# A change to a kernel

A Trainium2 kernel in raw Bass. Each change is traced through the code before it is run; then its result is given, and at the end why.

## The inputs

From the reference program:

~~~python
D_MODEL = 1024
BATCH = 1
SEQ = 256
DEPTH = 2
D_MIX = D_MODEL
N_GROUPS = 4
GROUP_WIDTH = D_MIX // N_GROUPS
HEAD_DIM = 64
N_HEADS_GROUP = GROUP_WIDTH // HEAD_DIM
CONF_KERNEL = 31
SHORT_KERNEL = 3
FFN_KERNEL = 3
D_FF = 2816
BLOCK_Q = 128
RET_CHUNK = 128
ROPE_BASE = 10000.0
NORM_EPS = 1e-6
N_IN_SLICES = 12
D_IN = N_IN_SLICES * GROUP_WIDTH
DEPTH_2 = 1
GRID_W = 64
CTX_LEN = 256
NH_M = 4
DQK_M = D_MODEL // 8
DV_M = D_MODEL // 4
MLSTM_CHUNK = 128
NH_D = 8
DH_D = D_MODEL // 16
Q_BLOCK = 128
N_EXPERTS = 32
TOP_K = 4
D_FF_2 = D_MODEL
SWIGLU_LIMIT = 7.0
SWIGLU_ALPHA = 1.702
EXPERT_BLOCK = 128
SPLIT_SIZES = (NH_M * DQK_M, NH_M * DQK_M, NH_M * DV_M, 4 * NH_M, NH_M * DV_M,
               NH_D * 2 * DH_D, NH_D * 2 * DH_D, NH_D * 2 * DH_D, D_MODEL, D_MODEL)
IN_COLS = sum(SPLIT_SIZES)
_drawn_inputs = setup_inputs
def setup_inputs(seed=0):
    out = dict(first_inputs(seed))
    for name, value in second_inputs(seed + 1).items():
        if name != "x":
            out[name + "_2"] = value
    return out
def setup_inputs(seed=0):
    import zlib
    import numpy as np
    out = dict(_drawn_inputs(seed))
    spreads = {}
    factors = {'conf_ln_b': 4.476,
     'ctx_2': 2.887,
     'ada_b_2': 4.112,
     'norm1_g_2': 8.0,
     'norm2_g_2': 6.953,
     'mlstm_gate_b_2': 2.72,
     'mlstm_norm_g_2': 8.0,
     'diff_lambda_2': 8.0,
     'diff_norm_g_2': 8.0,
     'router_b_2': 8.0,
     'exp_b1_2': 28.921,
     'exp_b2_2': 64.0,
     'final_norm_g_2': 8.979}
    for name, (base, spread) in spreads.items():
        noise = np.random.default_rng([zlib.crc32(name.encode()), seed]).standard_normal(out[name].shape)
        drawn = base * np.exp(spread * noise) if base else spread * noise
        out[name] = jnp.asarray(drawn.astype(out[name].dtype))
    for name, factor in factors.items():
        out[name] = (out[name] * factor).astype(out[name].dtype)
    return out
~~~

## The kernel

This version passes the check below. Parts that the changes do not touch are left out, as marked.

~~~python
from contextlib import ExitStack
import numpy as np
import concourse.bass as bass
from concourse import mybir
F32 = mybir.dt.float32
F32R = mybir.dt.float32r
ALU = mybir.AluOpType
ACT = mybir.ActivationFunctionType
AX = mybir.AxisListType.X
P = 128
T = 256
TT = T // P
D = 1024
KC = D // P
DEPTH = 2
GW = 256
HD = 64
NH = GW // HD
# ... lines 19 to 26 left out
XHAT_AT = 2526
CAT_AT = XHAT_AT + 2 * 2048
HALF = 2048
# ... lines 30 to 33 left out
UNIT = 1024
# ... lines 35 to 53 left out
def shape_constants():
    c = np.zeros((P, N_CONST), np.float32)
    def put(name, a):
        at, n = CONSTS[name]
        c[:, at:at + n] = np.asarray(a, np.float32).reshape(P, n)
    i = np.arange(P)
    put("ident", np.eye(P))
    put("ones", np.ones((P, P)))
    put("suffix", i[:, None] >= i[None, :])
    strict = (i[:, None] < i[None, :]).astype(np.float32)
    mask = np.concatenate([strict, np.ones((P, P)), strict], axis=1)
    put("sb_mask", mask)
    put("sb_neg", np.where(mask > 0, 0.0, -1e30))
    log_gamma = np.log1p(-np.exp2(-5.0 - np.arange(NH)))
# ... lines 68 to 72 left out
        decay.append(np.concatenate([diag, full, diag], axis=1) * SCALE)
    put("ret_decay", np.stack(decay, axis=1))
    inv = (np.float32(10000.0) ** (-np.arange(0, HD, 2, dtype=np.float32) / np.float32(HD))).astype(np.float32)
    pos = (i[:, None] + P * np.arange(TT)[None, :]).astype(np.float32)
    ang = (pos[:, :, None] * inv[None, None, :]).astype(np.float32)
    cos, sin = np.cos(ang), np.sin(ang)
    put("ret_cos", np.tile(np.concatenate([cos, cos], -1)[:, :, None, :], (1, 1, NH, 1)))
    put("ret_sin", np.tile(np.concatenate([-sin, sin], -1)[:, :, None, :], (1, 1, NH, 1)))
# ... lines 81 to 84 left out
LAYER_SLOTS += [("down", 5)]
assert 2 * len(LAYER_SLOTS) % RING == 0
LAYER_ROUNDS = 2 * len(LAYER_SLOTS) // RING
# ... lines 88 to 94 stand in the diff
    kind, g = LAYER_SLOTS[slot]
    if kind == "down":
        return ("D", 3) if n == len(UNITS) - 1 else None
    return ({"in": "s", "up": "U"}[kind], 2 * g + j // 2) if j % 2 else None
PASSES = [(0, 0), (0, 1), (1, 0)]
# ... lines 100 to 114 left out
ST = 2 * TT
S = ST * P
NHD, DHD = 8, 64
N_EXP, TOP_K = 32, 4
CAP = 64
PAIRS = N_EXP // 2
W_IN2_COLS = dict(mq=0, mk=512, mv=1024, gates=2048, mo=2064, dq=3088, dk=4112, dv=5136, pa=6160, pb=7184)
LAM_INIT = 0.2
LIMIT, ALPHA = 7.0, 1.702
# ... lines 124 to 130 stand in the diff
def shape_constants2():
    c = np.zeros((P, N_CONST2), np.float32)
    def put(name, a):
        at, n = CONSTS2[name]
        c[:, at:at + n] = np.asarray(a, np.float32).reshape(P, n)
    i = np.arange(P)
    d = i % DHD
    nf = DHD // 4
    inv = (np.float32(10000.0) ** (-np.arange(nf, dtype=np.float32) / np.float32(nf))).astype(np.float32)
    tok = np.arange(T)
# ... lines 141 to 143 left out
    put("rope_cos", np.cos(ang))
    put("rope_sin", np.where(first[:, None], -np.sin(ang), np.sin(ang)))
    partner = np.where(first, i + nf, i - nf)
    put("partner", partner[:, None] == i[None, :])
# ... lines 148 to 154 stand in the diff
B2_SLOTS += [("mv", 0), ("ada", 8), ("ada", 9), ("mv", 1), ("ada", 10), ("ada", 11), ("mo", 0), ("mo", 1)]
B2_SLOTS += [(k, g) for g in (0, 1) for k in ("dv", "dq", "dk")]
# ... lines 157 to 161 left out
for _n, (_kind, _s) in enumerate(B2_SLOTS):
# ... lines 163 to 178 left out
            ITEM_UNIT[_kind, _tiles * _s + _i] = ITEM_UNIT[_kind, _tiles * (_s + 1) - 1]
B2_BANKS = []
# ... lines 181 to 187 stand in the diff
B2_BANKS += [("ada", 10, 2), ("ada", 11, 0)] + [("mo", i, 4 + i) for i in range(4)]
B2_BANKS += [("mR", 10, 1), ("mR", 11, 2), ("MR", 0, 3)]
# ... lines 190 to 197 left out
B2_BANKS += _heads_banks()
for _g in (0, 1):
    B2_BANKS += [("dv", 4 * _g + i, i) for i in range(4)]
    if _g == 0:
        B2_BANKS += [("AT", i, 4 + i) for i in range(4)]
    B2_BANKS += [("dq", 4 * _g, 4), ("dk", 4 * _g, 5), ("rot", 4 * _g, 4)]
    for _h in range(4 * _g, 4 * _g + 4):
        B2_BANKS += [("S", 4 * _h + i, i) for i in range(4)]
        B2_BANKS += [("dq", _h + 1, 4), ("dk", _h + 1, 5)] if _h % 4 < 3 else []
        B2_BANKS += [("PT", 2 * _h, 7), ("PT", 2 * _h + 1, 6)]
        B2_BANKS += [("rot", _h + 1, 4)] if _h % 4 < 3 else []
        B2_BANKS += [("O", _h, 5)]
for _g in (0, 1):
    B2_BANKS += [("pa", 2 * _g, 4), ("pa", 2 * _g + 1, 5), ("pb", 2 * _g, 6), ("pb", 2 * _g + 1, 7)]
    B2_BANKS += [("BT", i, i) for i in range(4)] if _g == 0 else []
    B2_BANKS += [("wa", 2 * _g, 0), ("wa", 2 * _g + 1, 1), ("wb", 2 * _g, 2), ("wb", 2 * _g + 1, 3)]
B2_BANKS += [("Y", i, 4 + i) for i in range(4)]
B2_BANKS += [("R", i, i) for i in range(4)]
B2_BANKS += [("L", 0, 4), ("PC", 0, 5), ("CN", 0, 6), ("gT", 0, 7)]
B2_BANKS += [("YM", i, i) for i in range(4)]
MOE_BANKS = [("G", 0, 4), ("G", 1, 5), ("GLU", 0, 6), ("LIN", 0, 7), ("GLU", 1, 4), ("LIN", 1, 5),
             ("ST", 0, 6), ("AT2", 0, 7), ("OUT", 0, 4), ("OUT", 1, 5), ("AT2", 1, 6)]
PAIR_SLOTS = [("w1", x, q) for q in range(4) for x in (0, 1)] + [("w2", x, q) for q in range(2) for x in (0, 1)]
PLACE_OF_HALF = {s: i for i, s in enumerate((5, 6, 7, 8, 9, 10, 11, 3, 4, 0, 1, 2))}
PAIR_RING = 6
PACKED_KINDS = [slot for slot in B2_SLOTS if slot[0] not in ("ada", "wa", "wb", "wo")]
# ... lines 224 to 230 left out
B2_WHERE, B2_FILLS = bank_rounds(B2_BANKS)
# ... lines 232 to 241 left out
def build_program(nc, w, out):
    with ExitStack() as ctx:
        def sb(name, n, p=P):
            return ctx.enter_context(nc.sbuf_tensor(name, [p, n], F32))
# ... lines 246 to 256 stand in the diff
        work = sb("work", WORK)
        offset = [0]
# ... lines 259 to 312 left out
        def extra(n, *shape):
            at = extra_at[0]
            extra_at[0] += n
            assert extra_at[0] <= CAT_AT + 1024 + 4096
            return shaped(work[:, at:at + n], shape)
# ... lines 318 to 322 left out
        def at(start, n, *shape):
            assert start + n <= WORK
            return shaped(work[:, start:start + n], shape)
# ... lines 326 to 333 stand in the diff
            a, n = CONSTS2[name]
            return const2[:, a:a + n]
        flatten = lambda v: v.rearrange("p a b -> p (a b)")
        low, mid = 0, XHAT_AT + TT * D
# ... lines 338 to 344 stand in the diff
        m_v = at(high, ST * NHM * 258, ST, NHM, 258)
        m_kT = at(high + 4128, NHM * S, NHM, S)
# ... lines 347 to 350 left out
        decay = [at(low, 2 * ST * T, 2, ST * T), at(XHAT_AT, 2 * ST * T, 2, ST * T)]
# ... lines 352 to 354 left out
        d_kT = at(high, 4 * S, 4, S)
        d_v = at(high + 2048, ST * 512, ST, 512)
# ... lines 357 to 360 left out
        probs = at(low, 2048, 2, 2, S)
        b_row = xhat
        squares = at(low, 2 * D)
        b_outT = at(high, KC * T, KC, T)
        gate_a, gate_bb = at(low, 1024), at(low + 1024, 1024)
# ... lines 366 to 372 left out
        pick = at(mid + 1024, TT * P, TT, P)
# ... lines 374 to 377 left out
        actT = at(low, KC * P, KC, P)
        pick_e = at(low + 1024, P)
        gT = at(low + 1152, T)
# ... lines 381 to 394 left out
        passes = ctx.enter_context(nc.sbuf_tensor("passes", [P, 1], mybir.dt.int32))
        small = sb("small", 944)
# ... lines 397 to 405 left out
        gates = tiny(64, ST, 16)
        f_neg, f_abs, f_min, log_f = (tiny(32, ST * 2, 4) for _ in range(4))
        g_sub = tiny(32, ST, 8)
# ... lines 409 to 419 left out
        filled = [sem(f"bank{b}_filled") for b in range(8)]
        evacuated = [sem(f"bank{b}_evacuated") for b in range(8)]
        half_loaded = [sem(f"half_slot{s}_loaded") for s in range(RING)]
        expert_loaded = [sem(f"expert_slot{s}_loaded") for s in range(PAIR_RING)]
        hT_high_ready, w_high_ready, w_split, unit_used, product_ready, ff_high_ready, c_loaded = (
            sem(n) for n in ("hT_high_ready", "weights_high_ready", "weights_split", "unit_used", "ff_product_ready",
                             "ff_high_ready", "c_loaded"))
        slot_free = sem("slot_free")
        const_loaded, x_loaded, mix_par_loaded, ffn_par_loaded = (
            sem(n) for n in ("const_loaded", "x_loaded", "mix_par_loaded", "ffn_par_loaded"))
        zeros_ready, tables_loaded = sem("zeros_ready"), sem("tables_loaded")
        x_ready = sem("x_ready")
        act_step, dve_step = sem("act_step"), sem("dve_step")
        rms_ready, xhat_tile_ready, xhat_ready = (sem(n) for n in ("rms_ready", "xhat_tile_ready", "xhat_ready"))
        x_tile_ready, head_rms_ready = sem("x_tile_ready"), sem("head_rms_ready")
        sb_abs, sb_log, sb_soft, sb_arg, sb_attn = (
            sem(n) for n in ("sb_abs_ready", "sb_log_ready", "sb_soft_ready", "sb_arg_ready", "sb_attn_ready"))
        rq_ready, rk_ready, ret_var_ready, ret_std_ready, ret_ready = (
            sem(n) for n in ("rq_ready", "rk_ready", "ret_var_ready", "ret_std_ready", "ret_ready"))
        conf_ready, conf_sq_ready, conf_normed, conf_cat = (
            sem(n) for n in ("conf_conv_ready", "conf_sq_ready", "conf_normed", "conf_cat_ready"))
        sc_cat = sem("sc_cat_ready")
        tap_ready, silu_ready, ff_ready = (sem(n) for n in ("first_tap_ready", "silu_ready", "ff_ready"))
        out_stored = sem("out_stored")
        names = ("early_loaded ctx_loaded g_bias_loaded norm_row_loaded late_loaded siluc_ready scale1_ready ctx_hat_ready "
# ... lines 445 to 447 left out
        (early_loaded, ctx_loaded, g_bias_loaded, norm_row_loaded, late_loaded, siluc_ready, scale1_ready, ctx_hat_ready,
         gate_abs_ready, gate_log_ready, gate_ready, cummax_ready, m_neg_ready, decay_exp_ready,
         h_ready, h_normed, lam_sum_ready, lam_exp_ready, qk_ready, row_max_ready, probs_ready,
         attn_ready, b_normed, y_ready) = (sem(n) for n in names)
        pairs_step, mask_ready, exp_ready, gates_ready, passes_ready = (
            sem(n) for n in ("pairs_step", "chosen_ready", "exp_ready", "expert_gates_ready", "passes_ready"))
        b1_zeroed, picks_ready, sig_ready, hidden_ready, combined, out_ready = (
            sem(n) for n in ("b1_rows_zeroed", "picks_ready", "glu_sigmoid_ready", "hidden_ready", "pair_combined",
# ... lines 456 to 463 stand in the diff
            b, n = earlier_fills(key, l)
            pe.wait_ge(evacuated[b], n + 1)
            return psum[:, b, :]
        def take(eng, key, l):
            b, n = earlier_fills(key, l)
            eng.wait_ge(filled[b], n + 1)
            return psum[:, b, :]
        def after_evacuation(eng, key, l):
# ... lines 472 to 478 stand in the diff
            return half_place(h % RING)
        def slot_ready(pe, n, l, n_k):
# ... lines 481 to 488 left out
        def unit_weights(n, v):
            slot, j = UNITS[n]
            kind, g = LAYER_SLOTS[slot]
# ... lines 492 to 498 stand in the diff
            raw = half_place(h % RING)
            if n_k == KC:
                return raw.rearrange("p (k n) -> p k n", k=KC)[:, :, (j % 2) * P:(j % 2 + 1) * P], h
            at = j % (n_units // 2) * UNIT
            return raw[:, at:at + UNIT].rearrange("p (k n) -> p k n", k=n_k), h
# ... lines 504 to 510 left out
            slot, j = B2_UNITS[n]
            return 2 * slot + j // 2
        def unit_weights2(n, v):
# ... lines 514 to 520 stand in the diff
                return raw.rearrange("p (k n) -> p k n", k=KC)[:, :, (j % 2) * P:(j % 2 + 1) * P]
            return raw.rearrange("p (k n) -> p k n", k=4)[:, 2 * (j % 2):2 * (j % 2) + 2, :]
        def units_ahead(split, units):
# ... lines 524 to 529 left out
        def next_units(h):
            return ITEM_UNIT["dk", h + 1] if h % 4 < 3 else ITEM_UNIT["dk", h] + UNIT_BUFFERS
# ... lines 532 to 534 left out
        def slot_used(eng, l, n):
            kind, s = B2_SLOTS[n] if l == L2 else LAYER_SLOTS[n]
            last_item = {"ada": s, "wa": 2 * s + 1, "wb": 2 * s + 1}
# ... lines 538 to 555 left out
        def last_unit(kind, g):
            return max(n for n, (slot, _) in enumerate(UNITS) if LAYER_SLOTS[slot] == (kind, g))
        def ffn_stages(split, convolve, finish):
            n, pending, whole = MIX_UNITS, None, None
            for slot in range(8, len(LAYER_SLOTS)):
# ... lines 561 to 569 left out
                        if i == 3:
                            pending, whole = None, pending
                if kind == "up":
# ... lines 573 to 579 stand in the diff
            rows = expert_place(n).rearrange("p (k n) -> p k n", k=n_k)
            return lambda k, c0, c1: rows[:, k, c0:c1]
        def over_pairs(eng, pair):
# ... lines 583 to 601 left out
        def _(sp):
            def load_slot(l, n):
# ... lines 604 to 606 left out
                elif kind == "down":
                    pairs_ = w["ffn_down"][l]
                    two = [pairs_[2 * s + h] if s < 5 else pairs_[10, :, h * UNIT:(h + 1) * UNIT] for h in (0, 1)]
# ... lines 610 to 613 left out
                elif kind in ("ada", "wa", "wb"):
                    two = [w[{"ada": "ada_w_2", "wa": "w_branch_a_2", "wb": "w_branch_b_2"}[kind]][s, h] for h in (0, 1)]
# ... lines 616 to 637 left out
            def pair(it, j):
                for n, (kind, xx, q) in enumerate(PAIR_SLOTS):
# ... lines 640 to 642 left out
                    sp.dma_start(expert_place(n), src).then_inc(expert_loaded[n % PAIR_RING], 16)
# ... lines 644 to 649 left out
        def _(pool):
# ... lines 651 to 654 left out
            for dst, src in ((flatten(gate_w), w["gate_w_2"]),
# ... lines 656 to 659 left out
                pool.dma_start(dst, src).then_inc(early_loaded, 16)
# ... lines 661 to 677 left out
        def _(act):
# ... lines 679 to 696 left out
            def evac(key, l, out_, in_, func=ACT.Copy, **kw):
                nc.scalar.activation(out_, in_, func, **kw).then_inc(evacuated[bank_of(key)], 1)
# ... lines 699 to 710 left out
            def layer(l):
                n_step[0] = 0
                def split(n):
# ... lines 714 to 717 left out
                    nc.scalar.activation(unit_weights(n, 0), raw, ACT.Copy).then_inc(w_high_ready, 1)
# ... lines 719 to 747 left out
                evac(("s", 10), l, flat(sc_c), take(act, ("s", 10), l))
                act.wait_ge(sb_arg, l + 1)
                nc.scalar.activation(z, z, ACT.Exp).then_inc(sb_attn, 1)
                for c in (0, 1):
                    evac(("SB", c), l, catT[:, 2 + c, :], take(act, ("SB", c), l)[:, 0:T])
                after_evacuation(act, ("CM", 0), l)
                nc.scalar.activation(conf_sq, conf, ACT.Square).then_inc(conf_sq_ready, 1)
                evac(("CV", 0), l, conf_gate[:, 0, :], take(act, ("CV", 0), l)[:, 0:T], ACT.Sqrt,
# ... lines 756 to 764 left out
                evac(("RT", 0), l, flat(catT[:, 4:6, :]), take(act, ("RT", 0), l))
                split_until(MIX_UNITS + UNIT_BUFFERS - 1)
# ... lines 767 to 770 left out
                def first_tap(g, u):
# ... lines 772 to 774 left out
                    for c in (0, 1):
                        at = COL_FFN_W + (2 * FFC) * 2 + u * FFC + 2 * g + c
                        ins = nc.scalar.activation(taps[:, g % 2, 2 * u + c, :], b[:, c * T:(c + 1) * T],
                                                   ACT.Copy, scale=cols[:, at:at + 1])
# ... lines 779 to 782 left out
                def high_part(g):
# ... lines 784 to 786 left out
                    nc.scalar.activation(ffT_split[:, 0, 2 * (g % 4):2 * (g % 4) + 2, :], taps[:, g % 2, 0:2, :], ACT.Copy
# ... lines 788 to 791 left out
            def second():
# ... lines 793 to 797 left out
                def split(n):
                    if n >= UNIT_BUFFERS:
                        after_unit2(act, n - UNIT_BUFFERS)
                    half_ready(act, unit_half2(n), l)
                    nc.scalar.activation(unit_weights2(n, 0), unit_weights2(n, None), ACT.Copy).then_inc(w_high_ready, 1)
                split_until = units_ahead(split, B2_UNITS)
                def projected(key):
# ... lines 805 to 812 stand in the diff
                act.wait_ge(ctx_loaded, 16)
                act.wait_ge(xhat_ready, 2 * L2 + 1)
# ... lines 815 to 817 left out
                split_until(UNIT_BUFFERS - 1)
                for q in range(8):
                    key, v, t0, i = ("XT", 0, T, q) if q < 4 else ("CT", 1, 0, q - 4)
                    if i % 2 == 0:
                        b = take(act, (key, i), l)
                        if q >= 4:
                            act.wait_ge(u_ready, q - 3)
# ... lines 825 to 830 left out
                    nc.scalar.activation(uT_split[:, 0, 2 * i:2 * i + 2, t0:t0 + T],
                                         u_rows[:, i, :].rearrange("p (c t) -> p c t", c=2), ACT.Copy).then_inc(u_high_ready, 1)
                for i in (0, 1):
                    evac(("mq", i), l, flat(m_qT[:, 2 * i:2 * i + 2, :]), projected(("mq", i)), scale=DQK ** -0.5)
# ... lines 835 to 840 stand in the diff
                nc.scalar.activation(f_abs, f_abs, ACT.Ln, bias=1.0).then_inc(gate_log_ready, 1)
                for i in (0, 1):
                    evac(("mv", i), l, m_v[:, i, 0:2, 0:DV], projected(("mv", i)).rearrange("p (h e) -> p h e", h=2))
                for i in (2, 3, 4, 5, 6, 7):
                    evac(("mv", i), l, m_v[:, i % 4, 2 * (i // 4):2 * (i // 4) + 2, 0:DV],
# ... lines 846 to 848 left out
                for i in range(4):
                    evac(("mo", i), l, o_row[:, i % 2, 512 * (i // 2):512 * (i // 2 + 1)], projected(("mo", i)), ACT.Sigmoid)
# ... lines 851 to 865 left out
                def values(g):
                    for i in range(4 * g, 4 * g + 4):
                        evac(("dv", i), l, d_v[:, i % 4, :], projected(("dv", i)))
                def raws(h):
                    evac(("dq", h), l, raw[:, h % 2, 0:T], projected(("dq", h))[:, 0:T])
                    b = projected(("dk", h))
                    nc.scalar.activation(d_kT[:, h % 4, 0:T], b[:, 0:T], ACT.Copy)
                    evac(("dk", h), l, raw[:, h % 2, T:S], b[:, T:S])
                def softmax(h):
                    for t in range(TT):
                        act.wait_ge(row_max_ready, 2 * h + t + 1)
                        for m in (0, 1):
                            b = psum[:, bank_of(("S", 4 * h + 2 * t + m)), :]
                            ins = nc.scalar.activation(probs[:, t, m, :], b, ACT.Exp, bias=neg_max[:, t, m:m + 1],
                                                       scale=DHD ** -0.5, accum_out=row_sum[:, t, m:m + 1])
                            ins.then_inc(evacuated[bank_of(("S", 4 * h + 2 * t + m))], 1)
                def out_of(h):
                    for t in range(TT):
                        evac(("PT", 2 * h + t), l, aT[:, t, :], take(act, ("PT", 2 * h + t), l))
                def head_rows(h):
                    evac(("O", h), l, b_row[:, :, h * P:(h + 1) * P],
                         take(act, ("O", h), l)[:, 0:T].rearrange("p (t e) -> p t e", t=TT))
                for h in range(NHD):
                    if h % 4 == 0:
                        values(h // 4)
                        if h == 0:
                            for i in range(4):
                                evac(("AT", i), l, flat(a_outT[:, 2 * i:2 * i + 2, :]), take(act, ("AT", i), l))
# ... lines 894 to 952 left out
        def _(dve):
# ... lines 954 to 1004 left out
            def layer(l):
# ... lines 1006 to 1104 left out
                nc.vector.tensor_tensor(retg, b, wide(ret_mu), ALU.subtract).then_inc(evacuated[bank_of(("RO", 0))], 1)
# ... lines 1106 to 1119 left out
                split_until(MIX_UNITS + UNIT_BUFFERS - 1)
# ... lines 1121 to 1142 left out
                def low_part(g):
                    dve.wait_ge(ff_high_ready, l * 11 + (g + 1))
                    nc.vector.tensor_tensor(ffT_split[:, 1, 2 * (g % 4):2 * (g % 4) + 2, :], taps[:, g % 2, 0:2, :],
                                            ffT_split[:, 0, 2 * (g % 4):2 * (g % 4) + 2, :], ALU.subtract).then_inc(ff_ready, 1)
# ... lines 1147 to 1149 left out
            def second():
                n_step[0] = 0
                l = L2
                norm_g = cols2[:, 0:2 * KC].rearrange("p (a k) -> p a k", a=2)
# ... lines 1154 to 1161 stand in the diff
                                            ).then_inc(w_split, 1)
                split_until = units_ahead(split, B2_UNITS)
# ... lines 1164 to 1167 left out
                def spread_rows(n):
                    i = 0 if n < 6 else 1
                    cut = slice(512 * (n % 2), 512 * (n % 2) + 512)
                    b = take(dve, ("mR", n), l)
                    nc.vector.tensor_tensor(g_rows[:, i, cut], g_rows[:, i, cut], b, ALU.add
                                            ).then_inc(evacuated[bank_of(("mR", n))], 1)
# ... lines 1174 to 1191 left out
                split_until(UNIT_BUFFERS - 1)
                for q in range(8):
                    key, v, t0, i = ("XT", 0, T, q) if q < 4 else ("CT", 1, 0, q - 4)
                    if i % 2:
                        b = take(dve, (key, i), l)
                        if q >= 4:
                            dve.wait_ge(u_ready, q - 3)
# ... lines 1199 to 1203 left out
                    dve.wait_ge(u_high_ready, q + 1)
                    hi, lo = (uT_split[:, a, 2 * i:2 * i + 2, t0:t0 + T] for a in (0, 1))
                    nc.vector.tensor_tensor(lo, u_rows[:, i, :].rearrange("p (c t) -> p c t", c=2), hi, ALU.subtract
                                            ).then_inc(u_ready, 1)
                split_until(unit2("mv", 0, 1))
                ones_col = m_v[:, :, :, DV:DV + 1]
                step(nc.vector.memset(ones_col, 1.0), l, wait=False)
# ... lines 1211 to 1220 stand in the diff
                step(nc.vector.tensor_scalar(f_min, f_gate, 0.0, None, ALU.min), l)
                nc.vector.tensor_tensor(f_abs, f_gate, f_neg, ALU.max).then_inc(gate_abs_ready, 1)
# ... lines 1223 to 1225 left out
                nc.vector.tensor_tensor(log_f, f_min, f_abs, ALU.subtract).then_inc(gate_ready, 1)
# ... lines 1227 to 1230 left out
                nc.vector.tensor_tensor(g_sub.rearrange("p s (d h) -> p (s d) h", d=2), in_gate, f_sum, ALU.subtract
                                        ).then_inc(evacuated[bank_of(("F", 9))], 1)
                for d in (0, 1):
# ... lines 1234 to 1237 left out
                    nc.vector.tensor_scalar(cummax[d][0][:, at0:at0 + T], b[:, T:S], ctx_max[0:NHM, d:d + 1], None,
# ... lines 1239 to 1261 left out
                nc.vector.scalar_tensor_tensor(out=mn, in0=b, scalar=-1.0, in1=f_neg[:, 0:4, :],
                                               op0=ALU.mult, op1=ALU.subtract).then_inc(evacuated[bank_of(("MR", 0))], 1)
                after_evacuation(dve, ("MR", 0), l)
                nc.vector.tensor_scalar(m_neg, m_neg, 88.0, None, ALU.min).then_inc(m_neg_ready, 1)
                def decay_args(h):
# ... lines 1267 to 1269 left out
                    for d in (0, 1):
                        for st in range(ST):
                            g = g_sub[:, st, 4 * d + h:4 * d + h + 1]
                            ins = nc.vector.tensor_scalar(decay[h % 2][:, d, st * T:(st + 1) * T], b[:, d * T:(d + 1) * T],
                                                          g, 0.0, ALU.subtract, ALU.max)
                            if d == 0 or st < ST - 1:
# ... lines 1276 to 1340 left out
                def rope(h):
# ... lines 1342 to 1351 left out
                    for m in (0, 1):
                        rows = slice(64 * m, 64 * m + 64)
                        step(nc.vector.tensor_tensor(d_q[rows, 2 * (h % 4) + m, :], r[rows, 0:T], turned[rows, 0:T], ALU.add),
                             l, wait=False)
                    nc.vector.tensor_tensor(d_kT[:, h % 4, T:S], r[:, T:S], turned[:, T:S], ALU.add).then_inc(qk_ready, 1)
# ... lines 1357 to 1535 left out
        def _(pe):
            def mm(out_, lhsT, rhs, first=True, last=True):
                return nc.tensor.matmul(out_, lhsT, rhs, start=first, stop=last)
            def done(ins, key):
                ins.then_inc(filled[bank_of(key)], 1)
            def transposed(key0, l, n, rows=xhat, wait=True):
# ... lines 1542 to 1554 left out
            def transposed_pair(key, l, rows):
                b = fill(pe, key, l)
                for c in (0, 1):
                    for t in range(TT):
                        ins = nc.tensor.transpose(b[:, c * T + t * P:c * T + (t + 1) * P],
                                                  rows[:, t, c * P:(c + 1) * P], ident)
                done(ins, key)
            def diagonal_scores(key, l, keysT, queries, h):
                b = fill(pe, (key, h), l)
                mm(b[:, 0:T], keysT[:, h // 2, 0:P], queries[:, h, :])
                done(mm(b[:, T:DIAG], keysT[:, h // 2, P:T], queries[:, h, P:T]), (key, h))
            def tokens_down(key, l, n, lhs, ks, first, last, free):
                wt = slot_ready(pe, n, l, 4)
                for i in range(4):
                    t, half = divmod(i, 2)
                    for kk in ks:
                        ins = mm(psum[:, bank_of((key, i)), :], lhs[:, kk, t * P:(t + 1) * P],
                                 wt(kk % 4, half * 512, (half + 1) * 512), first and kk == ks[0], last and kk == ks[-1])
                    if last:
                        done(ins, (key, i))
                if free:
                    ins.then_inc(free, 1)
            def second():
# ... lines 1578 to 1593 left out
                def column_unit(b, kind, s, j, t0):
                    wu = next_unit(kind, s, j)
                    for k in range(KC):
                        for i, (a, v) in enumerate(PASSES):
                            ins = mm(b, wu[a][:, k, :], uT_split[:, v, k, t0:S], k + i == 0, k == KC - 1 and i == 2)
                    item = item_of_unit(n_unit[0] - 1)
                    ins.then_inc(filled[bank_of(item)] if item else unit_used, 1)
                def summed(b, lhs, rhs, n_k=KC):
                    for k in range(n_k):
                        ins = mm(b, lhs(k), rhs(k), k == 0, k == n_k - 1)
                    return ins
                pe.wait_ge(siluc_ready, 1)
                def ada_follow(n):
                    if n == 0:
                        pe.wait_ge(early_loaded, 96)
                    after_evacuation(pe, ("ada", n), l)
                    rows = ada_rows[:, n % 2, :]
                    if n in (4, 5, 10, 11):
                        b = fill(pe, ("mR", n), l)
                        done(mm(b, cst2("spread"), rows), ("mR", n))
                    else:
                        i, j = (0, n) if n < 4 else (1, n - 6)
                        b = psum[:, bank_of(("mT", i)), :]
                        if j == 0:
# ... lines 1618 to 1624 stand in the diff
                    for n in ns:
                        wt = next_slot("ada", n)
                        b = fill(pe, ("ada", n), l)
                        for k in range(KC):
                            q = k % 4
                            ins = mm(b[32 * q:32 * q + 32, :], siluc[:, k, :], wt(k, 0, 512), k < 4, k >= 4)
                        done(ins, ("ada", n))
                ada(0, 1)
                ada_follow(0)
                ada(2)
                ada_follow(1)
                ada(3)
# ... lines 1637 to 1641 left out
                pe.wait_ge(u_ready, 4)
# ... lines 1643 to 1646 left out
                        column_unit(b[:, c * T:(c + 1) * T], "mq", 0, 2 * i + c, T)
                ada(4, 5)
                pe.wait_ge(u_ready, 8)
# ... lines 1650 to 1662 stand in the diff
                    for j in range(4):
                        wu = next_unit(key, s, j)
                        for i, st in enumerate(tiles):
                            item = (key, len(tiles) * s + i)
                            b = fill(pe, item, l) if j == 0 else psum[:, bank_of(item), :]
                            for k in (0, 1):
                                for q, (a, v) in enumerate(PASSES):
                                    ins = mm(b, uT_split[:, v, 2 * j + k, st * P:(st + 1) * P], wu[a][:, k, :],
                                             j + k + q == 0, j == 3 and k == 1 and q == 2)
                            if j == 3:
                                done(ins, item)
                        if j < 3:
# ... lines 1675 to 1680 stand in the diff
                b = fill(pe, ("F", 9), l)
                prefix = cst2("prefix")
                for st in range(ST):
                    terms = [(s_, ones) for s_ in range(st)] + [(st, prefix)]
                    for n, (s_, tri) in enumerate(terms):
                        mm(b[:, 8 * st:8 * st + 4], tri, log_f[:, 2 * s_, :], n == 0, n == len(terms) - 1)
                    whole = [0, 1] if st >= TT else []
                    later = [s_ for s_ in range(st + 1, TT if st < TT else ST)]
                    terms = [(s_, ones) for s_ in whole + later] + [(st, suffix)]
                    for n, (s_, tri) in enumerate(terms):
                        ins = mm(b[:, 8 * st + 4:8 * st + 8], tri, log_f[:, 2 * s_ + 1, :], n == 0,
                                 n == len(terms) - 1)
                done(ins, ("F", 9))
                after_evacuation(pe, ("F", 9), l)
                for d in (0, 1):
                    b = fill(pe, ("GT", d), l)
                    for st in range(ST):
                        ins = nc.tensor.transpose(b[0:NHM, st * P:(st + 1) * P], g_sub[:, st, 4 * d:4 * d + 4], ident)
                    done(ins, ("GT", d))
                ada_follow(6)
                ada_follow(7)
                ada(8, 9)
                token_rows("mv", 1, range(ST))
                ada_follow(8)
                ada_follow(9)
                ada(10, 11)
# ... lines 1707 to 1712 left out
                for t in range(TT):
                    for d in (0, 1):
                        i = 2 * t + d
                        at_ = P * (1 - d) + t * P
                        ins = nc.tensor.transpose(b[:, 4 * i:4 * i + 4], cummax[d][0][:, at_:at_ + P], ident[0:NHM, 0:NHM])
                done(ins, ("MR", 0))
                for i in (0, 1):
                    after_evacuation(pe, ("mq", i), l)
                def m_scores(h):
                    b = fill(pe, ("MB", h), l)
                    pick_h = ident[0:NHM, h:h + 1].broadcast_to([NHM, P])
                    for d in (0, 1):
                        ins = mm(b[:, d * T:(d + 1) * T], pick_h, cummax[d][0][:, P * (1 - d):P * (1 - d) + T])
                    done(ins, ("MB", h))
                    after_evacuation(pe, ("mk", h), l)
                    for q in (0, 1):
                        b = fill(pe, ("QK", 2 * h + q), l)
                        for c in (0, 1):
                            st = 2 * q + c
                            ins = mm(b[:, c * T:(c + 1) * T], m_kT[:, h, st * P:(st + 1) * P], m_qT[:, h, :])
                        done(ins, ("QK", 2 * h + q))
# ... lines 1734 to 1858 left out
                def part_mm(b, xx, lhs, rhs, first=False, last=False):
                    rows = slice(CAP * xx, CAP * (xx + 1))
# ... lines 1861 to 1893 left out
                    done(nc.tensor.transpose(b[:, P:T], pick_gated[:, 1, :], ident), ("ST", 0))
# ... lines 1895 to 1928 left out
            def layer(l):
# ... lines 1930 to 1987 left out
                for c in (0, 1):
                    b = fill(pe, ("SB", c), l)
                    for h in (2 * c, 2 * c + 1):
                        rows = slice((h % 2) * HD, (h % 2 + 1) * HD)
# ... lines 1992 to 2017 left out
                for n in range(MIX_UNITS, len(UNITS)):
# ... lines 2019 to 2029 left out
                    else:
                        kk = 4 * g + j
# ... lines 2032 to 2057 left out
    return np.ascontiguousarray(np.concatenate([chunks(inputs[n]) for n in names], axis=2))
def pack_cols2(inputs):
    ada = np.asarray(inputs["ada_b_2"])[0].reshape(6, D)[[0, 1, 3, 4]].reshape(-1)
# ... lines 2061 to 2079 left out
def pack_weights(inputs):
# ... lines 2081 to 2086 left out
    gates = w_in2[:, W_IN2_COLS["gates"]:W_IN2_COLS["gates"] + 16]
# ... lines 2088 to 2109 left out
~~~

## The check

Each version is built for the chip and then run in the instruction-level simulator with its race detector on. The run must end, and the outputs must be finite and agree with the reference within bounds. A version can fail by a data race, a semaphore race, a deadlock, NaN or inf, wrong values, a read of memory that it has not written, or a refusal by the build. The simulator fills memory that was never written with NaN and refuses most reads of bytes that still belong to an earlier tile.

## Change 1, to the kernel above

~~~diff
--- before.py
+++ after.py
@@ -88,7 +88,7 @@
 MIX_UNITS = 24
 UNITS = [(n, j) for n, _slot in enumerate(LAYER_SLOTS) if _slot[0] != "out" for j in range(2 if _slot == ("down", 5) else 4)]
 UNIT_BUFFERS = 3
-GATE_SPLIT = 2 * KC * 16
+WEIGHTS_AT = 0
 assert len(UNITS) % UNIT_BUFFERS == 0
 def item_of_layer_unit(n):
     slot, j = UNITS[n]
@@ -124,7 +124,7 @@
 CONSTS2 = {}
 _at = 0
 for _name, _n in (("rope_cos", T), ("rope_sin", T), ("partner", P), ("prefix", P), ("before", P), ("iota", CAP),
-                  ("pick", 2), ("spread", P)):
+                  ("pick", 16), ("spread", P)):
     CONSTS2[_name] = (_at, _n)
     _at += _n
 N_CONST2 = _at
@@ -148,7 +148,7 @@
     put("prefix", i[:, None] <= i[None, :])
     put("before", i[:, None] < i[None, :])
     put("iota", np.tile(np.arange(CAP), (P, 1)))
-    put("pick", (i % 32)[:, None] == np.arange(2)[None, :])
+    put("pick", (i % 32)[:, None] == np.arange(16)[None, :])
     put("spread", np.tile((i % 32 == 0)[:, None], (1, P)))
     return c
 B2_SLOTS = [("ada", n) for n in range(4)] + [("mq", 0), ("ada", 4), ("ada", 5), ("mk", 0), ("ada", 6), ("ada", 7)]
@@ -181,7 +181,7 @@
 B2_BANKS += [("ada", 0, 0), ("ada", 1, 1), ("mT", 0, 2), ("ada", 2, 0), ("ada", 3, 1)]
 B2_BANKS += [("XT", i, i) for i in range(4)] + [("CT", i, 4 + i) for i in range(4)]
 B2_BANKS += [("mq", 0, 0), ("mq", 1, 1), ("ada", 4, 6), ("ada", 5, 7)] + [("mk", h, 2 + h) for h in range(4)]
-B2_BANKS += [("mg", 0, 6), ("mR", 4, 0), ("mR", 5, 1), ("ada", 6, 2), ("ada", 7, 3)]
+B2_BANKS += [("mg", 0, 6), ("mR", 4, 0), ("mR", 5, 1), ("gates", 0, 2), ("ada", 6, 2), ("ada", 7, 3)]
 B2_BANKS += [("mv", i, 4 + i) for i in range(4)]
 B2_BANKS += [("F", 9, 0), ("GT", 0, 1), ("GT", 1, 2), ("mT", 1, 3), ("ada", 8, 0), ("ada", 9, 1)]
 B2_BANKS += [("mv", 4 + i, 4 + i) for i in range(4)]
@@ -246,11 +246,11 @@
         def sem(name):
             return ctx.enter_context(nc.semaphore(name))
         psum = ctx.enter_context(nc.psum_tensor("psum", [P, 8, 512], F32))
-        with (nc.sbuf_tensor("split_weights", [P, GATE_SPLIT + UNIT_BUFFERS * 2 * UNIT], F32R) as split_w,
+        with (nc.sbuf_tensor("split_weights", [P, WEIGHTS_AT + UNIT_BUFFERS * 2 * UNIT], F32R) as split_w,
               nc.sbuf_tensor("split_rows", [P, 2 * (KC + 8) * T], F32R) as split_x):
             pass
         assert UNIT_BUFFERS * 2 * UNIT + 2 * (KC + 8) * T == 7 * HALF
-        slots = sb("slots", GATE_SPLIT + 12 * HALF)
+        slots = sb("slots", WEIGHTS_AT + 12 * HALF)
         const = sb("const", N_CONST)
         x_row = sb("x_row", TT * D)
         stats = sb("stats", 64)
@@ -326,8 +326,9 @@
         ctx_row = extra(TT * D, TT, D)
         const2 = extra(N_CONST2)
         cols2 = extra(2 * KC + 4 * KC)
-        gate_w = extra(KC * 16, KC, 16)
-        gate_b = extra(16)
+        gate_rows = extra(KC * 16 + 16)
+        gate_w = gate_rows[:, 0:KC * 16].rearrange("p (k n) -> p k n", k=KC)
+        gate_b = gate_rows[:, KC * 16:]
         lam_row = extra(4 * DHD, 4, DHD)
         router_b = extra(N_EXP)
         def cst2(name):
@@ -338,7 +339,8 @@
         ada_rows = at(CAT_AT, 1024, 2, 512)
         uT_split = split_x[:, :].rearrange("p (s k t) -> p s k t", s=2, k=KC)
         u_rows = at(low, 4 * 512, 4, 512)
-        gate_w_split = split_w[:, 0:GATE_SPLIT].rearrange("p (s k n) -> p s k n", s=2, k=KC)
+        u_parts = slots[:, WEIGHTS_AT + UNIT_BUFFERS * 2 * UNIT:WEIGHTS_AT + 7 * HALF].rearrange("p (s k t) -> p s k t", s=2, k=KC)
+        gate_parts = at(low, 512)
         high = CAT_AT + 1024 + 4096
         g_rows = at(WORK - 2048, 2048, 2, D)
         top = WORK - 2048
@@ -456,8 +458,7 @@
                              "out_ready"))
         expert_slot_free, expert_load_claimed = sem("expert_slot_free"), sem("expert_load_claimed")
         L2 = DEPTH
-        u_high_ready, u_ready, gate_w_high, gate_w_ready = (
-            sem(n) for n in ("u_high_ready", "u_ready", "gate_weights_high_ready", "gate_weights_split"))
+        u_high_ready, u_ready = sem("u_high_ready"), sem("u_ready")
         def bank_of(key):
             return earlier_fills(key, 0)[0]
         def fill(pe, key, l):
@@ -472,7 +473,7 @@
             b, n = earlier_fills(key, l)
             eng.wait_ge(evacuated[b], n + 2)
         def half_place(s):
-            at = GATE_SPLIT + HALF * PLACE_OF_HALF[s]
+            at = WEIGHTS_AT + HALF * PLACE_OF_HALF[s]
             return slots[:, at:at + HALF]
         def half_ready(eng, h, l):
             eng.wait_ge(half_loaded[h % RING], 16 * (l * LAYER_ROUNDS + (h // RING + 1)))
@@ -492,7 +493,7 @@
             rows = kind == "in" and 2 * g + j // 2 in ROW_SLICES
             n_k = 1 if kind == "down" else 4 if rows else KC
             if v is not None:
-                at = GATE_SPLIT + (2 * (n % UNIT_BUFFERS) + v) * UNIT
+                at = WEIGHTS_AT + (2 * (n % UNIT_BUFFERS) + v) * UNIT
                 return split_w[:, at:at + UNIT].rearrange("p (k n) -> p k n", k=n_k)
             n_units = sum(s == slot for s, _ in UNITS)
             h = 2 * slot + j // (n_units // 2)
@@ -514,7 +515,7 @@
             slot, j = B2_UNITS[n]
             columns = B2_SLOTS[slot][0] in COLUMN_SLOTS
             if v is not None:
-                at_ = GATE_SPLIT + (2 * (n % UNIT_BUFFERS) + v) * UNIT
+                at_ = WEIGHTS_AT + (2 * (n % UNIT_BUFFERS) + v) * UNIT
                 return split_w[:, at_:at_ + UNIT].rearrange("p (k n) -> p k n", k=KC if columns else 2)
             raw = half_place(unit_half2(n) % RING)
             if columns:
@@ -573,7 +574,7 @@
                     assert pending is None
                     pending = g
         def expert_place(n):
-            at = GATE_SPLIT + 2 * HALF * (n % PAIR_RING)
+            at = WEIGHTS_AT + 2 * HALF * (n % PAIR_RING)
             return slots[:, at:at + 2 * HALF]
         def expert_slot(pe, it, n, n_k):
             pe.wait_ge(expert_loaded[n % PAIR_RING], 16 * (2 * it) + 16 * (n // PAIR_RING + 1))
@@ -805,8 +806,6 @@
                     split_until(ITEM_UNIT[key] + 2)
                     return take(act, key, l)
                 rms_of_x(l, 2 * L2 + 1)
-                act.wait_ge(early_loaded, 96)
-                nc.scalar.activation(gate_w_split[:, 0], gate_w, ACT.Copy).then_inc(gate_w_high, 1)
                 def ada_rows_out(*ns):
                     for n in ns:
                         evac(("ada", n), l, ada_rows[:, n % 2, :], take(act, ("ada", n), l))
@@ -835,6 +834,7 @@
                 ada_rows_out(4, 5)
                 for h in range(NHM):
                     evac(("mk", h), l, m_kT[:, h, :], projected(("mk", h)))
+                evac(("mg", 0), l, gate_parts, take(act, ("mg", 0), l))
                 ada_rows_out(6, 7)
                 act.wait_ge(gate_abs_ready, 1)
                 step(nc.scalar.activation(f_abs, f_abs, ACT.Exp, scale=-1.0), l)
@@ -1154,8 +1154,6 @@
                 ada_b = cols2[:, 2 * KC:6 * KC].unsqueeze(2).broadcast_to([P, 4 * KC, 2])
                 dve.wait_ge(early_loaded, 96)
                 step(nc.vector.tensor_copy(iota, cst2("iota")), l, wait=False)
-                dve.wait_ge(gate_w_high, 1)
-                nc.vector.tensor_tensor(gate_w_split[:, 1], gate_w, gate_w_split[:, 0], ALU.subtract).then_inc(gate_w_ready, 1)
                 def split(n):
                     dve.wait_ge(w_high_ready, DEPTH * len(UNITS) + n + 1)
                     nc.vector.tensor_tensor(unit_weights2(n, 1), unit_weights2(n, None), unit_weights2(n, 0), ALU.subtract
@@ -1211,10 +1209,10 @@
                 for d in (0, 1):
                     for i in (0, 1):
                         step(nc.vector.memset(cummax[d][i], 0.0), l, wait=False)
-                b = take(dve, ("mg", 0), l)[:, 0:ST * 16].rearrange("p (s n) -> p s n", n=16)
+                b = take(dve, ("gates", 0), l)[:, 0:ST * 16].rearrange("p (s n) -> p s n", n=16)
                 nc.vector.tensor_tensor(gates, b, gate_b.unsqueeze(1).broadcast_to([P, ST, 16]), ALU.add
-                                        ).then_inc(evacuated[bank_of(("mg", 0))], 1)
-                after_evacuation(dve, ("mg", 0), l)
+                                        ).then_inc(evacuated[bank_of(("gates", 0))], 1)
+                after_evacuation(dve, ("gates", 0), l)
                 by_dir = gates.rearrange("p s (d g h) -> p (s d) g h", d=2, g=2)
                 in_gate, f_gate = by_dir[:, :, 0, :], by_dir[:, :, 1, :]
                 step(nc.vector.tensor_scalar(f_neg, f_gate, -1.0, None, ALU.mult), l, wait=False)
@@ -1618,7 +1616,7 @@
                             fill(pe, ("mT", i), l)
                         for c in range(4):
                             at_ = 8 * j + 2 * c
-                            ins = mm(b[:, at_:at_ + 2], rows[:, c * P:(c + 1) * P], cst2("pick"))
+                            ins = mm(b[:, at_:at_ + 2], rows[:, c * P:(c + 1) * P], cst2("pick")[:, 0:2])
                         if j == 3:
                             done(ins, ("mT", i))
                 def ada(*ns):
@@ -1650,13 +1648,13 @@
                 skip_slot("mk", 0)
                 for h in range(NHM):
                     column_unit(fill(pe, ("mk", h), l), "mk", 0, h, 0)
-                pe.wait_ge(gate_w_ready, 1)
                 b = fill(pe, ("mg", 0), l)
-                for st in range(ST):
-                    for k in range(KC):
-                        for i, (a, v) in enumerate(PASSES):
-                            ins = mm(b[:, 16 * st:16 * st + 16], uT_split[:, v, k, st * P:(st + 1) * P],
-                                     gate_w_split[:, a, k, :], k + i == 0, k == KC - 1 and i == 2)
+                for kk in (0, 1):
+                    for v in (0, 1):
+                        for q in range(4):
+                            k = 4 * kk + q
+                            ins = mm(b[32 * q:32 * q + 32, :], gate_rows[:, 16 * k:16 * k + 32], u_parts[:, v, k, 0:S],
+                                     kk + v == 0, kk + v == 2)
                 done(ins, ("mg", 0))
                 def token_rows(key, s, tiles):
                     skip_slot(key, s)
@@ -1675,6 +1673,11 @@
                             ins.then_inc(unit_used, 1)
                 ada_follow(4)
                 ada_follow(5)
+                after_evacuation(pe, ("mg", 0), l)
+                b = fill(pe, ("gates", 0), l)
+                for st in range(ST):
+                    ins = mm(b[:, 16 * st:16 * st + 16], gate_parts[:, st * P:(st + 1) * P], cst2("pick"))
+                done(ins, ("gates", 0))
                 ada(6, 7)
                 token_rows("mv", 0, range(ST))
                 pe.wait_ge(gate_ready, 1)
~~~

### Trace

1. Hunks in order.
- `GATE_SPLIT` (256) becomes `WEIGHTS_AT = 0`. `split_w`, `slots`, `half_place`, `unit_weights`, `unit_weights2` and `expert_place` all shift down by 256 words.
- Constant `pick` grows from 2 to 16 columns, on host and chip.
- Bank list: `("gates", 0, 2)` is inserted after `("mR", 5, 1)` and before `("ada", 6, 2)`. `mg` stays in bank 6.
- `gate_w` and `gate_b` become views of one 144-column `gate_rows`.
- `gate_w_split` goes. `u_parts` (a view of `slots`) and `gate_parts = at(low, 512)` come.
- Semaphores `gate_w_high` and `gate_w_ready` go, with the ACT copy, the DVE subtract and the PE wait.
- ACT gains an evacuation of `mg`. DVE takes `gates` instead of `mg`.
- `ada_follow` reads `cst2("pick")[:, 0:2]`.
- PE forms `mg` with four 32-row outputs, then four `gates` matmuls against `pick` before `ada(6, 7)`.

2. Does `u_parts` name the bytes of `uT_split`? `split_w` takes 3*2*1024 = 6144 words and `split_x` takes 2*(8+8)*256 = 8192. `slots` takes the same base after the `with` closes. `u_parts` runs from 6144 to 7*2048 = 14336, which is 8192 words split as s=2, k=8, t=512. `uT_split` has the same s, k, t order. 6144 words are 24576 bytes, a round size, so no padding is expected between the two. The views coincide.

3. Is all of it written before the read? ACT writes high parts and DVE low parts for q = 0..7: q=0 covers k 0,1 at t 256..511, q=3 covers k 6,7, and q=4..7 cover t 0..255. Each DVE subtract follows `dve.wait_ge(u_high_ready, q + 1)` and increments `u_ready`. PE has `pe.wait_ge(u_ready, 8)` ahead of `mk` and so ahead of `mg`. Both parts over all 512 tokens are there. They are ordinary float words when read as F32, and high plus low gives u.

4. Stationary operand `gate_rows[:, 16 * k:16 * k + 32]`: k=0 gives columns 0..31, k=3 gives 48..79, k=7 gives 112..143, exactly the end of 144. Columns 16..31 of each slice are the next k's weights, or `gate_b` for k=7. Who writes them? The pool DMA into `flatten(gate_w)` increments `early_loaded`, and PE waits for 96 in `ada_follow(0)`. The DMA line for `gate_b` is left out, but its reader on DVE shows only the wait on `early_loaded` at 96, so it appears to be in that group.

5. Is `gate_rows` still intact at this later time? Previously `gate_w` was consumed early. `gate_b` beside it and `const2` are read at this time or later, and they come from the same `extra` allocator, whose bound `CAT_AT + 1024 + 4096` equals `high`. `m_v` begins at `high` and `m_kT` at `high + 4128`, and `ada_rows` covers only `CAT_AT..CAT_AT+1024`. No printed write reaches it.

6. `mg` groups, in order (kk, v): (0,0) has start true for q=0..3; (0,1) and (1,0) have neither flag; (1,1) has stop. Four starts share bank 6, but each output is one full quadrant, 32q..32q+31. The Trainium skill's PSUM page says first_mm clears the bank only over written quadrants, and groups in different quadrants are independent. So q=1's start does not disturb q=0. Moving width is S = 512 F32, one bank. `ada` uses the same output partitions; 32 output rows come from 32 stationary columns, contraction is 128 partitions on both sides.

7. Arithmetic. Row 32q+n, n<16, holds the sum over kk of w[4kk+q][n] times u. `gates` computes `gate_parts[:, st*P:(st+1)*P]` transposed times `pick`: output [128 tokens, 16]. `pick` is one where p % 32 == n, so column n adds rows n, 32+n, 64+n, 96+n: all eight k. Rows 16..31 of a quadrant match nothing, and being finite they add zero. The four matmuls, at columns 0, 16, 32, 48, each start and stop; a later start clears bits but not data. The DVE view `[:, 0:64]` as (s n) matches.

8. `pick[:, 0:2]` equals the old two-column table. `spread` moves by 14 in `CONSTS2` on both sides. `const2` is now 256+256+384+64+16+128 = 1104. The visible extras are 2048+1104+48+144+256+32 = 3632. The allocator's start and lines 318 to 322 are left out, so the bound's total cannot be formed; growth is 14 words. `slots` shrinks by 256 words, so the overall SBUF falls.

9. `gate_parts` occupies work 0..511, also `u_rows[:, 0, :]`. The last reader there is the DVE subtract of q=4. ACT's write follows `take(act, ("mg", 0), l)`, hence PE's `mg`, hence `u_ready` 8. Ordered.

10. Could another writer hit low 0..511 before PE's `gates` reads it? DVE's `memset(cummax[d][i], 0.0)` runs before `take(dve, ("gates", 0), l)` and its address is left out. However `decay[0]` is low 0..2047 and is written for h=0, while `m_scores(1)` to `m_scores(3)` still read `cummax[d][0]`. So those buffers cannot lie there in the passing kernel. The first `decay[0]` write comes after DVE's own wait on `filled` for `gates`, which follows PE's reads. Closed by that take.

11. PE's read-after-write: `after_evacuation(pe, ("mg", 0), l)` waits for the ACT evacuation's own completion increment. DVE now consumes `gates` and waits with `after_evacuation(dve, ("gates", 0), l)` before deriving `f_neg`.

12. Bank order. Bank 2: mk0, gates, ada6. PE issues mk0, then gates, then `ada(6, 7)`, agreeing. Bank 6: ada4, mg, mv2, agreeing with issue order. Evacuators: ACT for mk0, DVE for gates, ACT for ada6; bank 6 is all ACT. Each next fill waits for the previous evacuation, so increments from ACT and DVE on `evacuated[2]` are ordered.

13. Is there a cycle? Let mv's first unit be N. DVE reaches `gates` after `split_until(unit2("mv", 0, 1))`, unit N+1. ACT made its high part in `projected(("mk", 3))`, which splits to (N-1)+2 = N+1, needing unit N-2, mk's third, used. PE passes that before `mg`. ACT then evacuates mk3 and `mg`, before `ada_rows_out(6, 7)`. PE runs `mg`, follows 4 and 5 (whose ada evacuations ACT issued earlier), then `gates`. DVE evacuates it, PE fills ada6, ACT proceeds, and only then waits on `gate_abs_ready`, which DVE gives without needing ada6. No cycle.

14. Removed waits. ACT loses `act.wait_ge(early_loaded, 96)`. Does ACT read an early table? `iota` and the `ada_b` addition are on DVE, and PE has its own wait. ACT's printed operands come from PSUM, from `u_rows`, from the raw weights behind `half_ready`, or from steps DVE signals. Lines 815 to 830 are partly left out; nothing printed shows an unguarded read. No printed reader of the two removed semaphores remains.

15. Weighing. No printed line yields a fault. The riskiest new access is PE's F32 read of `u_parts` through `slots`, closed by `pe.wait_ge(u_ready, 8)` and the 6144-word offset; next is `gate_parts` over `u_rows`, closed by the `mg` take. Remaining doubt sits in the unseen `extra` bound and the dropped ACT wait. The forecast is a pass.

Verdict before the run: it passes the check (chance of passing: 86 in 100).

### Result

The version read memory that it had not written, or went out of bounds.

~~~text
RuntimeError: Attempt to read data for sbuf tensor slots (id: 8) accessed memory that's potentially conflicting with
  - split_rows (line 250, 
~~~

## Trying a fix

The message refuses a read through `slots` because its bytes conflict with `split_rows`, the tensor that line 250 allocates as `split_x`; the text is cut after that line number. The change makes `u_parts` a view of `slots` from 6144 to 14336, since 3*2*1024 = 6144 and 7*2048 = 14336. Those 8192 words are `split_x`. ACT and DVE write them through `uT_split`, so they belong to `split_rows` when the `mg` matmuls read them under the other name. The address and `pe.wait_ge(u_ready, 8)` are right; the owner is wrong. The repair must name the same words through `split_x`, yet as F32 to match `gate_rows`. Casting the view does both, whereas a copy would need more space and ordering. The other new view, `gate_parts`, lies in `work`, as `u_rows` does, and needs no such mend.

~~~diff
--- before.py
+++ after.py
@@ -340,5 +340,5 @@
         uT_split = split_x[:, :].rearrange("p (s k t) -> p s k t", s=2, k=KC)
         u_rows = at(low, 4 * 512, 4, 512)
-        u_parts = slots[:, WEIGHTS_AT + UNIT_BUFFERS * 2 * UNIT:WEIGHTS_AT + 7 * HALF].rearrange("p (s k t) -> p s k t", s=2, k=KC)
+        u_parts = split_x[:, :].bitcast(F32).rearrange("p (s k t) -> p s k t", s=2, k=KC)
         gate_parts = at(low, 512)
         high = CAT_AT + 1024 + 4096
~~~

The `mg` matmuls now read the words through the tensor that wrote them, with the same s, k, t order and both operands F32. No space, count or wait changes, so the orderings by `u_ready` and the banks stand. New risk: the cast of an F32R view may be refused by the build. A second fault could also show in the unseen load of `gate_b` or in the `gates` path, which the first run likely never reached. A pass is likelier. Chance of passing: 80 in 100.

The patched version passed the check.

The run confirms that reading the same words through `split_x` as F32 satisfies the check, and that no second fault hid behind the first; the patched version was not run on a chip. No address, value, wait or order differs from the failing version, so the patch mends the name of the owner and only quiets the check. It gives up nothing of the change, and the printed code shows no other place to mend.

## Why change 1 failed

The deciding rule is the check's own: it "refuses most reads of bytes that still belong to an earlier tile". Before the change, the printed lines wrote and read the split parts under the same tensor: u through `uT_split`, the gate weights through `gate_w_split`.

By the code, the failing version named the same addresses in the same layout, and its wait ordered the writes before the read, so a chip would read the intended words (not run). Only the checker objects.

The trace in hindsight. Step 2 is right about the addresses but stopped short. It asked "Does `u_parts` name the bytes of `uT_split`?", found that the addresses coincide, and closed there. Step 3 listed the ACT and DVE writes but never asked under which tensor name they were made. In the printed passing kernel the split data is written and read through `split_w` and `split_x`, and the raw weights are read through `slots` at `half_place`. The change was the first printed place to cross that line.

Step 15 is false where it says "No printed line yields a fault": the printed definition of `u_parts` and the `mg` matmuls yield it. It named this very read as the riskiest access, then closed it with a semaphore and an offset, neither of which bears on ownership. Step 10's certainty about `cummax` leans on an argument from the passing kernel rather than on its left-out address, and that argument covers only `cummax[d][0]`: the `memset` also writes `cummax[d][1]`, which no printed line places. Step 8's growth of 14 words is right.

To carry over. When a change reads bytes through a second tensor laid over the first, check who wrote them under which name, besides address and order; in this simulator a matching address does not make the read legal.
